# A change to a kernel

A Trainium2 kernel in raw Bass. Each change is traced through the code before it is run; then its result is given, and at the end why.

## The inputs

From the reference program:

~~~python
D_MODEL = 1024
BATCH = 1
SEQ = 128
DEPTH = 2
DEC_BATCH = 1
DEC_SEQ = 1024
PAST_LEN = 128
GRID_W = 64
EPS = 1e-6
N_BRANCH = 3
FN_WIDTH = D_MODEL // 4
FN_GROUPS = 4
POOL_WINDOWS = (2, 4, 8, 16)
POOL_WIDTH = D_MODEL // 4
POOL_GC = POOL_WIDTH // len(POOL_WINDOWS)
N_HEADS = 8
QK_NOPE = D_MODEL // 16
QK_ROPE = D_MODEL // 32
V_DIM = D_MODEL // 16
Q_RANK = D_MODEL // 4
KV_RANK = D_MODEL // 8
ATT_WIDTH = N_HEADS * V_DIM
ROPE_THETA = 10000.0
Q_BLOCK = 128
IN_SIZES = (FN_WIDTH, FN_WIDTH, POOL_WIDTH, POOL_WIDTH, Q_RANK, KV_RANK, QK_ROPE, ATT_WIDTH, N_BRANCH * D_MODEL)
IN_WIDTH = sum(IN_SIZES)
kernel_name = "hybrid_fourier_pool_mla_diffusion_step"
_drawn_inputs = setup_inputs
def setup_inputs(seed: int = 0) -> dict:
    key = jax.random.key(seed)
    ks = jax.random.split(key, 24)
    f32 = jnp.float32
    def nrm(k, shape, s):
        return jax.random.normal(k, shape, f32) * s
    return {
        'x_prompt': nrm(ks[0], (BATCH, SEQ, D_MODEL), 1.0),
        'x_sample': nrm(ks[1], (DEC_BATCH, DEC_SEQ, D_MODEL), 1.0),
        'cache_ckv': nrm(ks[2], (DEC_BATCH, DEPTH, PAST_LEN, KV_RANK), 1.0),
        'cache_krope': nrm(ks[3], (DEC_BATCH, DEPTH, PAST_LEN, QK_ROPE), 1.0),
        'c': nrm(ks[4], (DEC_BATCH, D_MODEL), 1.0),
        'c_ctx': nrm(ks[5], (D_MODEL,), 1.0),
        'norm_g': 1.0 + nrm(ks[6], (DEPTH, D_MODEL), 0.02),
        'w_mod': nrm(ks[7], (DEPTH, D_MODEL, 3 * D_MODEL), 0.5 * D_MODEL ** -0.5),
        'b_mod': nrm(ks[8], (DEPTH, 3 * D_MODEL), 0.01),
        'w_in': nrm(ks[9], (DEPTH, D_MODEL, IN_WIDTH), D_MODEL ** -0.5),
        'pool_w': nrm(ks[10], (DEPTH, len(POOL_WINDOWS), POOL_GC, POOL_GC), POOL_GC ** -0.5),
        'pool_scale': 1.0 + nrm(ks[11], (DEPTH, POOL_WIDTH), 0.02),
        'q_norm_g': 1.0 + nrm(ks[12], (DEPTH, Q_RANK), 0.02),
        'w_q_up': nrm(ks[13], (DEPTH, Q_RANK, N_HEADS * (QK_NOPE + QK_ROPE)), Q_RANK ** -0.5),
        'kv_norm_g': 1.0 + nrm(ks[14], (DEPTH, KV_RANK), 0.02),
        'w_kv_up': nrm(ks[15], (DEPTH, KV_RANK, N_HEADS * (QK_NOPE + V_DIM)), KV_RANK ** -0.5),
        'w_br_a': nrm(ks[16], (DEPTH, FN_WIDTH, D_MODEL), FN_WIDTH ** -0.5),
        'w_br_b': nrm(ks[17], (DEPTH, POOL_WIDTH, D_MODEL), POOL_WIDTH ** -0.5),
        'w_br_c': nrm(ks[18], (DEPTH, ATT_WIDTH, D_MODEL), ATT_WIDTH ** -0.5),
        'w_out': nrm(ks[19], (DEPTH, D_MODEL, D_MODEL), D_MODEL ** -0.5),
        'final_norm_g': 1.0 + nrm(ks[20], (D_MODEL,), 0.02),
    }
def setup_inputs(seed=0):
    import zlib
    import numpy as np
    out = dict(_drawn_inputs(seed))
    spreads = {}
    factors = {'cache_ckv': 8.0,
     'cache_krope': 8.0,
     'norm_g': 2.944,
     'b_mod': 3.979,
     'pool_scale': 8.0,
     'q_norm_g': 8.0,
     'w_q_up': 2.746,
     'kv_norm_g': 2.918,
     'final_norm_g': 2.947}
    for name, (base, spread) in spreads.items():
        noise = np.random.default_rng([zlib.crc32(name.encode()), seed]).standard_normal(out[name].shape)
        drawn = base * np.exp(spread * noise) if base else spread * noise
        out[name] = __import__('jax').numpy.asarray(drawn.astype(out[name].dtype))
    for name, factor in factors.items():
        out[name] = (out[name] * factor).astype(out[name].dtype)
    return out
~~~

## The kernel

This version passes the check below. Parts that the changes do not touch are left out, as marked.

~~~python
import numpy as np
from concourse import mybir
from concourse.alu_op_type import AluOpType as ALU
F32 = mybir.dt.float32
F32R = mybir.dt.float32r
ACT = mybir.ActivationFunctionType
AX = mybir.AxisListType
P = 128
D = 1024
DEPTH = 2
SEQ = 128
LAT = 1024
PAST = 128
TOK = LAT + SEQ
TT = TOK // P
# ... lines 16 to 19 left out
HEADS = 8
NOPE, ROPE, VDIM = 64, 32, 64
# ... lines 22 to 35 left out
def make_tables():
# ... lines 37 to 77 left out
    for g, w in enumerate(WINDOWS):
        rows = slice(64 * (g % 2), 64 * (g % 2) + 64)
        for e, (start, length) in enumerate(((0, LAT), (LAT - PAD, LAT), (0, SEQ), (SEQ - PAD, SEQ))):
# ... lines 81 to 83 left out
            edge[rows, g // 2, e] = w / (hi - lo + 1.0)
    return {"seq_dft": seq_dft, "chan_dft": chan, "rope_rows": rope_rows, "q_scale": q_scale,
            "edge": edge, "ident": np.eye(P), "vec_zero": np.zeros((P, 2, P))}
def bank_plan():
# ... lines 88 to 94 left out
    for l in range(DEPTH):
# ... lines 96 to 102 left out
        add(l, "attn", 6, 2, len(attention_items()))
        add(l, "score", 0, 5, HEADS * (3 * TT - 2))
        add(l, "mixed", 5, 1, HEADS * GROUPS)
# ... lines 106 to 110 left out
        if l == 0:
            add(l, "last", 6, 2, len(LATER) - later(GATE_ROWS)[0])
# ... lines 113 to 116 left out
    plan = {}
    for key, first, banks, count in phases:
        plan[key] = (first, banks, [used[first + i] for i in range(banks)])
        for i in range(banks):
            used[first + i] += len(range(i, count, banks))
    return plan
GATE_ROWS = 17
BRANCH_TILES = ((0, 2), (2, 4), (4, 8))
LATER = [(0, m) for m in range(16, 24)] + [(l, m) for l in range(1, DEPTH) for m in range(24)]
OUT_COLS = ((0, 256), (256, 640), (640, 1024))
OUT_TILES = ((4, 6), (0, 3), (3, 6))
OUT_DEST = (0, 1, 2, 3, 4, 5, 0, 1)
NORM_IN_OUT = {5: (0, 0, 3), 6: (0, 3, 6), 7: (0, 6, 8)}
NORM_IN_ROWS = {1: 1, 4: 2}
def later(u):
    units = 3 * KF - 2
    return range(len(LATER) * min(u, units) // units, len(LATER) * min(u + 1, units) // units)
def later_item(n):
# ... lines 135 to 141 stand in the diff
    return 1 if m % TT == 8 else 3
def score_item(m, c):
    h, j = divmod(m, TT)
    return h * (3 * TT - 2) + 3 * j + c
STEPS = TILES + 3
PE_STEP = (("turn", 0), ("score", 0), ("mix", 0), ("turn", 1), ("score", 1), ("mix", 1),
           ("turn", 2), ("score", 2), ("mix", 2))
DVE_STEP = (("beside", 0), ("unmix", 0), ("low", 0), ("sum", 0), ("max", 0), ("low", 1),
            ("max", 1), ("low", 2))
GATE_STEPS = (TILES - TT + 2, TILES - TT + 4)
BESIDE_STEPS = (1, 2, 3, 4, 5, 6)
def mix_slots(s):
    slots = [None, None, None]
    h, j = divmod(s, TT)
    if j in (3, 5, 7) and h < HEADS:
        slots[1], slots[2] = (h, (j - 3) // 2, (0, 1)), (h, (j - 3) // 2, (2, 3, 4))
    if j in (4, 6, 8) and h < HEADS:
        slots = [(h, (j - 4) // 2, (5,)), (h, (j - 4) // 2, (6, 7)), (h, (j - 4) // 2, (8,))]
# ... lines 160 to 168 stand in the diff
    h, j = divmod(s, TT)
    return (h // 2, j - 1) if h % 2 == 0 and 0 < h < HEADS and j in (1, 2) else None
def turned(m, c):
    if not 0 <= m < TILES:
        return None
    if parts(m) == 3:
        return c
# ... lines 176 to 182 stand in the diff
    h, j = divmod(s, TT)
    if j in BESIDE_STEPS and h + 1 < HEADS:
        n = BESIDE_STEPS.index(j)
        return [("qk"[n // 3], h + 1, n % 3)]
    return []
def attention_items():
    order = [(kind, 0, i) for kind in "kq" for i in range(3)]
    for s in range(STEPS):
        if 1 <= s <= TILES:
            order += [("t", s - 1, g) for g in range(parts(s - 1))]
        order += beside(s)
    return {key: n for n, key in enumerate(order)}
def hybrid_step(nc, x_prompt, x_sample, cache_ckv, cache_krope, c, c_ctx, norm_g, w_mod, b_mod, w_in,
                pool_w, pool_scale, q_norm_g, w_q_up, kv_norm_g, w_kv_up, w_br_a, w_br_b, w_br_c,
                w_out, final_norm_g, tab, y_prompt, y_sample, new_ckv, new_krope, park_hi, park_lo, rows_mid):
    plan = bank_plan()
    base = 16512
    class Region:
        def __init__(self, start, size):
            self.at, self.end = start, start + size
        def put(self, name, shape, dt=F32):
            t = nc.alloc_sbuf_tensor_at(name, [P] + shape, dt, offset=self.at)
            self.at += (4 * int(np.prod(shape)) + 31) // 32 * 32
            assert self.at <= self.end, name
            return t
# ... lines 208 to 213 left out
    def region(name):
        return Region(*starts[name])
    const = Region(at, 229344 - at)
    ident = const.put("ident", [P])
    kept_at = const.at
    q_scale = const.put("q_scale", [TOK])
    qtmp_at = const.at
    qtmp = const.put("q_value", [2, CH])
    ktmp = Region(qtmp_at, 4 * 2 * CH).put("key_value", [2 * CH])
    r = Region(qtmp_at, 1536)
    gq_rows = r.put("gq_rows", [QR])
    gkv_rows = r.put("gkv_rows", [KVR])
    pool_mat = const.put("pool_mat", [2, P])
    r = Region(kept_at, 4 * 2 * TOK)
    XB = r.put("branch_high_ab", [2, TOK], F32R)
    const.at = r.end
    gateB = Region(kept_at, 4 * 2 * TOK).put("gate_rows", [2, D])
    rope_at = const.at
# ... lines 232 to 243 stand in the diff
    vecT = const.put("vecT", [84])
    silu_c = const.put("silu_c", [KF, 2])
    ssq = const.put("ssq", [CT])
    root = const.put("root", [CT])
    rinv = const.put("rinv", [CT])
    lat_ssq = const.put("lat_ssq", [2 * TT])
    lat_root = const.put("lat_root", [2 * TT])
    lat_rinv = const.put("lat_rinv", [2 * TT])
    negmax = const.put("negmax", [2])
    partmax = const.put("partmax", [2, 4])
    partsum = const.put("partsum", [2, 4])
    rowsum = const.put("rowsum", [2])
    sum_inv = const.put("sum_inv", [2])
    BR = region("br").put("branch", [KF, TOK])
    BS = region("br").put("branch_split", [KF, TOK], F32R)
    windows = Region(starts["br"][0] + SZ_BR - 2 * 4 * POOLW, 2 * 4 * POOLW)
    winA = windows.put("winA", [POOLW])
    winB = windows.put("winB", [POOLW])
# ... lines 262 to 275 left out
    r = Region(dft_at, starts["xy"][0] + SZ_XY - dft_at)
    seq_dft = r.put("seq_dft", [9, 2 * P])
    chan_dft = r.put("chan_dft", [3, P])
    XR = r.put("spectrum", [2, 2, 6, P])
    H = region("r2").put("rows", [TT, D])
    Y = region("r2").put("merged", [KF, TOK])
    r = region("r2")
    atok = r.put("fourier_in", [TT, 256])
    qlat = r.put("qlat", [TT, QR])
    kvk = r.put("kvk", [KS, KVW])
    wkv_high = Region(r.at, 4 * HEADS * P).put("wkv_high", [HEADS, P], F32R)
    binp = r.put("pool_in", [2, POOLW])
    r = region("r2")
    PT = r.put("probsT", [2, 2, 9, 2 * P], F32R)
    ws_raw = region("ws").put("ws_raw", [2, 2, KF, P])
    r = region("raw")
    dft_sd = r.put("dft_sd", [8, 256])
    U = r.put("dft_u", [8, 256])
# ... lines 294 to 300 stand in the diff
    wkv = r.put("wkv", [HEADS, P])
    ckvT = r.put("ckvT", [KEYS], F32R)
    wq = r.put("wq_head", [2, 2, P], F32R)
    r = region("ws")
    qhat_low = r.put("qhat_low", [2, TOK], F32R)
    ckv_low = r.put("ckv_low", [KEYS], F32R)
    wq_low = r.put("wq_head_low", [2, 2, P], F32R)
    r = region("s")
    xhat = r.put("xhat", [CT, D])
    final_at = r.at
    vtmp = r.put("xn_value", [3, CH])
    finalB = Region(final_at, 4 * D).put("final_rows", [D])
    r = region("s")
    sig = r.put("sigmoids", [3, CH])
    prod = r.put("products", [2, CH])
    wbr_at = r.at
    wbr = r.put("branch_weights", [2, 4, P])
    wbr_high = r.put("branch_weights_high", [2, 4, P], F32R)
# ... lines 319 to 322 left out
    PS = nc.alloc_psum_tensor("ps", [P, 8, 512], F32)
    sems = {}
    def S(name):
        if name not in sems:
            sems[name] = nc.alloc_semaphore(name)
        return sems[name]
# ... lines 329 to 332 left out
    attn = attention_items()
# ... lines 334 to 341 left out
    def filled(eng, l, phase, n):
        b, use = item(l, phase, n)
        eng.wait_ge(bank_full[b], use + 1)
        return b
    def read_out(eng, l, phase, n):
        b, use = item(l, phase, n)
        eng.wait_ge(bank_free[b], use + 1)
# ... lines 349 to 385 left out
                       (l, "out", (u + 1) // 3 * TT + TT - 1))
        for d in range(6, 10):
            last_in[d] = (l, "out", 3 * TT - 1)
    arrivals = [0] * 4
    arrived_at = []
    for n, (srcs, _, _) in enumerate(units):
        arrivals[n % 4] += 16 * len(srcs)
        arrived_at.append(arrivals[n % 4])
    def split_dest(d):
        if d >= 6:
            return wlat[:, :, :, P * (d - 6):min(P * (d - 5), LATENT)]
        return bs[:, 4 + d if d < 2 else d - 2]
    def raw_unit(n):
        if n in in_place:
            return ws_raw[:, in_place[n], 1]
        return raw[:, n % 4, :, 0:units[n][0][0][2].shape[-1]]
    split_no = {u: k for k, (u, _, _) in enumerate(split_plan)}
    split_k = {key: split_no[n] for key, n in unit_at.items() if n in split_no}
# ... lines 404 to 416 stand in the diff
        for n in range(lo, hi):
            srcs = units[n][0]
            if n >= 4:
                _, k, release = units[n - 4]
                if k is not None:
                    sp.wait_ge(S("split_low"), k + 1)
                elif len(release) == 1:
                    sp.wait_ge(S("mod_sum"), release[0])
                else:
                    filled(sp, *release)
            for k0, k1, src in srcs:
                sp.dma_start(raw_unit(n)[:, k0:k1, :], src).then_inc(raw_in[n % 4], 16)
    def load_branch(sp, l, u):
        b3, j = divmod(u, KF)
        k0, k1 = BRANCH_TILES[b3]
        sp.dma_start(wbr[:, u % 2, 0:k1 - k0, :], wcols((w_br_a, w_br_b, w_br_c)[b3], l, j * P))\
            .then_inc(S(f"branch_in{u % 2}"), 16)
    def branch_high(k):
# ... lines 435 to 449 left out
    def _(sp):
# ... lines 451 to 472 left out
        for l in range(DEPTH):
# ... lines 474 to 501 left out
            filled(sp, l, "feat", 29)
            sp.dma_start(seq_dft[:], tab["seq_dft"]).then_inc(S("dft_in"), 16)
            sp.dma_start(chan_dft[:], tab["chan_dft"]).then_inc(S("dft_in"), 16)
            filled(sp, l, "attn", attn[("k", HEADS - 1, 2)])
            load_units(sp, unit_at[("gate", l, 0)], unit_at[("gate", l, 1)] + 1)
            for u in range(2):
                load_branch(sp, l, u)
            def back(full, parked, k0, k1, name, ch=None):
                sl = slice(0, TOK) if ch is None else slice(ch * CH, (ch + 1) * CH)
                sp.dma_start(full[:, k0:k1, sl].bitcast(F32), parked[:, k0:k1, sl]).then_inc(S(name), 16)
            filled(sp, l, "score", (HEADS - 1) * (3 * TT - 2) - 1)
            sp.wait_ge(S("v_ready"), HEADS * (l + 1))
            back(XH, park_hi, 0, KF, "xn_high_back")
            back(XL, park_lo, 3, 4, "xn_back")
            filled(sp, l, "score", HEADS * (3 * TT - 2) - 1)
            back(XL, park_lo, 0, 3, "xn_back")
            back(XL, park_lo, 4, 6, "xn_back")
            filled(sp, l, "attn", attn[("t", TILES - 2, 2)])
            for ch in range(NCH):
# ... lines 521 to 526 stand in the diff
                    load_branch(sp, l, u - 1)
                load_units(sp, at_unit, unit_at[("gate", l, u)] + 1)
                at_unit = max(at_unit, unit_at[("gate", l, u)] + 1)
            filled(sp, l, "branch", 3 * (3 * KF - 3) + 2)
            load_branch(sp, l, 3 * KF - 1)
            load_units(sp, at_unit, unit_at[("out", l, 4)] + 1)
            y_low_done(sp, l, NCH - 1)
            for t in range(TT):
                if l == 0:
                    src = xs[:, t, :] if t < 8 else x_prompt[0]
                else:
                    src = rows_mid[:, t, :]
                sp.dma_start(H[:, t, :], src).then_inc(S(f"rows_in{t // CT}"), 16)
            if l + 1 == DEPTH:
                sp.dma_start(finalB[:], final_norm_g.rearrange("(a d) -> a d", a=1).broadcast_to([P, D])).then_inc(S("final_in"), 16)
            hi = unit_at[("tok", l + 1, 3)] + 1 if l + 1 < DEPTH else len(units)
            load_units(sp, unit_at[("out", l, 5)], hi)
            if l + 1 < DEPTH:
                for t in range(TT):
# ... lines 546 to 555 left out
    def _(act):
# ... lines 557 to 596 left out
        read_out(act, 0, "vec", 0)
# ... lines 598 to 605 left out
        for l in range(DEPTH):
# ... lines 607 to 680 left out
            def exps(m, c):
                if c == 0:
                    act.wait_ge(S("negmax"), l * TILES + m + 1)
                    if m >= 2:
                        filled(act, l, "attn", attn[("t", m - 2, parts(m - 2) - 1)])
# ... lines 686 to 691 left out
            def turned_high(m, gg):
                h, j = divmod(m, TT)
                b = filled(act, l, "attn", attn[("t", m, gg)])
                if m == 0 and gg == 0:
                    act.wait_ge(S("stored"), 32 * (l + 1))
                if gg == 0:
                    if j < 8 and h * 4 + j // 2 >= 2:
                        hh, gr = divmod(h * 4 + j // 2 - 2, 4)
                        filled(act, l, "mixed", hh * GROUPS + gr)
                    if j == 8 and h:
                        filled(act, l, "mixed", h * GROUPS - 1)
                n = parts(m)
                ins = a.activation(turned_place(m, gg, 0), PS[:, b, 0:n * P].rearrange("p (k c) -> p k c", k=n), ACT.Copy)
                if gg == n - 1:
                    if j < 8 and j % 2 == 0 and h * 4 + j // 2 >= 2:
                        hh, gr = divmod(h * 4 + j // 2 - 2, 4)
                        act.wait_ge(S("gated"), (l * HEADS + hh) * GROUPS + gr + 1)
                    if j == 8 and h:
                        act.wait_ge(S("gated"), (l * HEADS + h) * GROUPS)
                    ins = a.activation(sums_place(m), PS[:, b, CH:CH + P], ACT.Copy)
# ... lines 712 to 718 stand in the diff
                rows = slice(VDIM * (hh % 2), VDIM * (hh % 2) + VDIM)
                lows = slice(VDIM * (1 - hh % 2), VDIM * (1 - hh % 2) + VDIM)
                a.activation(mixed_out[rows, 0:w], PS[lows, b, 0:w], ACT.Copy).then_inc(S("lifted"), 1)
            def beside_high(kind, h, i):
                if kind == "q":
                    sl = slice(i * CH, (i + 1) * CH)
                    read_out(act, l, "attn", attn[(kind, h, i)])
                    if h >= 2 and i == 0:
                        filled(act, l, "score", (h - 1) * (3 * TT - 2) - 1)
                    a.activation(qT[:, h % 2, 0, sl], qtmp[:, i % 2, :], ACT.Copy).then_inc(S("q_high"), 1)
                elif kind == "k":
                    b = filled(act, l, "attn", attn[(kind, h, i)])
                    c0, c1 = K_CHUNKS[i]
                    o = K_PLACES[i]
                    act.wait_ge(S("q_low"), (l * HEADS + h) * 3 + (3 if h else 0))
                    if i == 2:
                        act.wait_ge(S("k_low"), (l * HEADS + h) * 3 + 1)
                    elif l * HEADS + h:
                        act.wait_ge(S("k_low"), (l * HEADS + h) * 3)
                    a.activation(ktmp[0:NOPE, o:o + c1 - c0], PS[0:NOPE, b, 0:c1 - c0], ACT.Copy).then_inc(bank_free[b], 1)
# ... lines 739 to 745 stand in the diff
                    filled(act, l, "seq", 11)
                a.activation(vh[:, k0:k1, 0:4:3, :], pair_values(pair, k0, k1), ACT.Copy).then_inc(S("v_high"), 1)
            for i in range(3):
                beside_high("k", 0, i)
            values_high(0, 0)
            values_high(0, 1)
            for i in range(3):
                beside_high("q", 0, i)
            for s in range(STEPS):
                if s and mixed_in(s - 1):
                    lift(*mixed_in(s - 1))
                for c in range(3):
                    if turned(s - 1, c) is not None:
                        turned_high(s - 1, turned(s - 1, c))
                    if s < TILES and c < parts(s):
                        exps(s, c)
                    if c == 0 and s:
                        for it in beside(s - 1):
                            if it[0] == "q":
                                beside_high(*it)
                for it in beside(s):
                    if it[0] == "k":
                        beside_high(*it)
                if new_values(s):
# ... lines 770 to 776 stand in the diff
                k0, k1 = BRANCH_TILES[u // KF]
                act.wait_ge(S(f"branch_in{u % 2}"), 16 * (l * 3 * KF // 2 + u // 2 + 1))
                a.activation(wbr_high[:, u % 2, 0:k1 - k0, :], wbr[:, u % 2, 0:k1 - k0, :], ACT.Copy)\
                    .then_inc(S("wbr_high"), 1)
            act.wait_ge(S("q_low"), HEADS * 3 * (l + 1))
            branch_tile_high(0)
            branch_tile_high(1)
            branch_weights_high(0)
            def y_high(ch, j):
                sl = slice(ch * CH, (ch + 1) * CH)
                if ch == 0 and j == 0:
                    act.wait_ge(S("y_sum"), 48 * l + 45)
                if j == KF - 1:
                    act.wait_ge(S("y_sum"), 48 * l + 45 + ch + 1)
                a.activation(XH[:, j, sl], Y[:, j, sl], ACT.Copy).then_inc(S("y_high"), 1)
            for n in range(24):
                if n == KF:
                    filled(act, l, "branch", 3 * KF - 1)
                    branch_tile_high(2)
                    branch_tile_high(3)
                    act.wait_ge(S("gated"), HEADS * GROUPS * (l + 1))
# ... lines 798 to 806 left out
                for ch in range(NCH):
                    b = filled(act, l, "gate", 3 * n + ch)
                    if 3 * n + ch >= 3:
                        read_out(act, l, "branch", 3 * n + ch - 3)
# ... lines 811 to 840 left out
    def _(pool):
# ... lines 842 to 859 left out
        for l in range(DEPTH):
# ... lines 861 to 869 left out
            def pool_windows(kt, step):
# ... lines 871 to 873 left out
                if step == 0:
                    read_out(pool, l, "feat", 3 * kt + 2)
# ... lines 876 to 892 left out
            done = {"window": 6 * (l + 1), "q_low": l * HEADS * 3, "v_ready": l * HEADS, "gated": l * HEADS * GROUPS,
# ... lines 894 to 899 left out
            def values_low(pair, part):
                own_done()
                done["v_ready"] += 1
                pool.wait_ge(S("v_high"), l * HEADS + 2 * pair + part + 1)
                k0, k1 = VALUE_PARTS[part]
                g.tensor_tensor(vh[:, k0:k1, 1:3, :], pair_values(pair, k0, k1), vh[:, k0:k1, 0:4:3, :].bitcast(F32),
                                ALU.subtract).then_inc(S("v_ready"), 1)
            def q_low(h, i):
                own_done()
                done["q_low"] += 1
                pool.wait_ge(S("q_high"), (l * HEADS + h) * 3 + i + 1)
                sl = slice(i * CH, (i + 1) * CH)
                g.tensor_tensor(qT[:, h % 2, 1, sl], qtmp[:, i % 2, :], qT[:, h % 2, 0, sl].bitcast(F32), ALU.subtract)\
                    .then_inc(S("q_low"), 1)
            def k_split(h, i):
                own_done()
                n = (l * HEADS + h) * 3 + i
                done["k_low"] = n + 1
                read_out(pool, l, "attn", attn[("k", h, i)])
                c0, c1 = K_CHUNKS[i]
                x = ktmp[0:NOPE, K_PLACES[i]:K_PLACES[i] + c1 - c0]
                g.tensor_copy(kT[0:NOPE, h % 2, 0, c0:c1], x).then_inc(S("k_high"), 1)
                pool.wait_ge(S("k_high"), n + 1)
                g.tensor_tensor(kT[0:NOPE, h % 2, 1, c0:c1], x, kT[0:NOPE, h % 2, 0, c0:c1].bitcast(F32), ALU.subtract)\
                    .then_inc(S("k_low"), 1)
            def gated(hh, gr):
# ... lines 926 to 937 stand in the diff
                g.tensor_tensor(x, mixed_out[rows, 0:w], x, ALU.mult).then_inc(S("gated"), 1)
            pool.wait_ge(S("wkv_high"), l + 1)
            g.tensor_tensor(wkv_split[:], wkv[:], wkv_high[:].bitcast(F32), ALU.subtract).then_inc(S("wkv_low"), 1)
            read_out(pool, l, "feat", 29)
            for i in range(3):
                k_split(0, i)
            values_low(0, 0)
            values_low(0, 1)
            for i in range(3):
                q_low(0, i)
            own_done()
            done["kr_ready"] += 1
            for n in range(4):
                read_out(pool, l, "turn", 10 + n)
            g.tensor_copy(kT[NOPE:, 1, :, :], kT[NOPE:, 0, :, :].bitcast(F32)).then_inc(S("kr_ready"), 1)
            for s in range(STEPS):
                group = mixed_in(s)
                new = new_values(s)
                if new:
                    values_low(*new)
                if group:
                    gated(*group)
                for kind, hh, i in beside(s):
                    if kind == "q":
                        q_low(hh, i)
                    else:
                        k_split(hh, i)
# ... lines 965 to 974 left out
            def merged(u, ch):
                q = 3 * (u - KF) + ch
                sl = slice(ch * CH, (ch + 1) * CH)
                read_out(pool, l, "branch", 3 * u + ch)
                if u < 2 * KF:
                    read_out(pool, l, "branch", 3 * (u - KF) + ch)
# ... lines 981 to 996 left out
            for p in range(3):
                o0, o1 = OUT_COLS[p]
                for t in range(TT):
# ... lines 1000 to 1004 left out
                    read_out(pool, l, "out", n)
# ... lines 1006 to 1012 left out
    def _(dve):
# ... lines 1014 to 1033 left out
        def norm_dve(l, ch, f0=0, f1=KF):
            for f in range(f0, f1):
                n = ch * KF + f
                read_out(dve, l, "norm", n)
# ... lines 1038 to 1045 left out
        def later_modulation(n):
# ... lines 1047 to 1052 left out
            read_out(dve, 0, *later_item(n))
# ... lines 1054 to 1063 left out
                        v.tensor_scalar(acc, w, silu_c[:, k, cond:cond + 1], None, ALU.mult).then_inc(S("mod_sum"), 1)
# ... lines 1065 to 1075 left out
        read_out(dve, 0, "vec", 0)
# ... lines 1077 to 1085 left out
        read_out(dve, 0, "modt", 0)
        scales(0)
        norm_dve(0, 0)
        for l in range(DEPTH):
# ... lines 1090 to 1097 left out
            for t in range(TT):
                s = t if t < 8 else 9
                read_out(dve, l, "tok", TT + t)
# ... lines 1101 to 1135 left out
            def head_weights(h):
                u = h % 2
                if h >= 2:
                    filled(dve, l, "attn", attn[("q", h - 2, 2)])
# ... lines 1140 to 1162 left out
            def pool_edges(kt):
                dve.wait_ge(S("window"), 6 * l + (2 if kt == 0 else 6))
                for hf, wn in ((0, winA), (1, winB)):
                    rows = slice(64 * hf, 64 * hf + 64)
                    for e, o in enumerate((SAMPLE0, SAMPLE0 + LAT - PAD, PROMPT0, PROMPT0 + SEQ - PAD)):
                        ins = v.tensor_tensor(wn[rows, o:o + PAD], wn[rows, o:o + PAD], edge[rows, kt, e, :], ALU.mult)
                    ins.then_inc(S("edges"), 1)
                dve.wait_ge(S("edges"), 4 * l + 2 * kt + 2)
                for hf, wn in ((0, winA), (1, winB)):
                    rows = slice(64 * hf, 64 * hf + 64)
                    x = binp[rows, kt, PAD:POOLW - PAD]
                    v.scalar_tensor_tensor(x, wn[rows, PAD:POOLW - PAD], 1.0 / WINDOWS[2 * kt + hf], x, ALU.mult,
# ... lines 1175 to 1177 left out
            for n in range(6):
                kt, ch = n // 3, n % 3
                b = filled(dve, l, "pool", n)
                if n == 0:
                    read_out(dve, l, "feat", 6 * 3 - 1)
# ... lines 1183 to 1226 left out
            def query_values(h, i):
                b = filled(dve, l, "attn", attn[("q", h, i)])
# ... lines 1229 to 1235 left out
            for n in range(6):
                kt, part = n // 3, n % 3
# ... lines 1238 to 1240 left out
                if part == 0:
                    ins = v.tensor_tensor(z[:, 0:4, :], pb, z[:, 0:4, :], ALU.mult)
                elif part == 1:
# ... lines 1244 to 1256 left out
            def negmaxes(m):
                dve.wait_ge(S("partmax"), l * HEADS * (3 * TT - 2) + score_item(m, parts(m) - 1) + 1)
                if m >= 2:
                    read_out(dve, l, "score", score_item(m - 2, parts(m - 2) - 1))
                v.tensor_reduce(negmax[:, m % 2:m % 2 + 1], partmax[:, m % 2, 0:parts(m)], AX.X, ALU.max, negate=True)\
                    .then_inc(S("negmax"), 1)
            def turned_low(m, gg):
                b = filled(dve, l, "attn", attn[("t", m, gg)])
                dve.wait_ge(S("pt_high"), l * HEADS * (3 * TT - 2) + score_item(m, gg) + 1)
                n = parts(m)
                v.tensor_tensor(turned_place(m, gg, 1), PS[:, b, 0:n * P].rearrange("p (k c) -> p k c", k=n),
                                turned_place(m, gg, 0).bitcast(F32), ALU.subtract).then_inc(bank_free[b], 1)
            def sum_inverses(m):
                read_out(dve, l, "score", score_item(m, parts(m) - 1))
                g = l * TILES + m
                v.tensor_reduce(rowsum[:, m % 2:m % 2 + 1], partsum[:, m % 2, 0:parts(m)], AX.X, ALU.add)\
                    .then_inc(S("rowsum"), 1)
                dve.wait_ge(S("rowsum"), g + 1)
                if m >= 2:
                    filled(dve, l, "attn", attn[("t", m - 2, parts(m - 2) - 1)])
                v.reciprocal(sum_inv[:, m % 2:m % 2 + 1], rowsum[:, m % 2:m % 2 + 1]).then_inc(S("sum_inv"), 1)
# ... lines 1278 to 1284 stand in the diff
                v.tensor_tensor(mixed_out[rows, 0:w], PS[rows, b, 0:w], mixed_out[rows, 0:w], ALU.add)\
                    .then_inc(bank_free[b], 1)
            maxes(0, 0)
            maxes(0, 1)
            for s in range(STEPS):
                if s < TILES:
                    maxes(s, parts(s) - 1)
                    negmaxes(s)
                for what, c in DVE_STEP:
                    if what == "sum" and 1 <= s <= TILES:
                        sum_inverses(s - 1)
                    if what == "unmix" and s and mixed_in(s - 1):
                        unmix(*mixed_in(s - 1))
                    if what == "beside" and s:
                        for kind, hh, i in beside(s - 1):
                            if kind == "q":
                                query_values(hh, i)
                    if what == "max" and s + 1 < TILES and c < parts(s + 1) - 1:
                        maxes(s + 1, c)
                    if what == "low" and turned(s - 1, c) is not None:
                        turned_low(s - 1, turned(s - 1, c))
                h, j = divmod(s, TT)
# ... lines 1307 to 1313 stand in the diff
                dve.wait_ge(S("split_high"), k + 1)
                dve.wait_ge(S("split_low"), k)
                d = split_dest(dest)
                v.tensor_tensor(d[:, 1], raw_unit(n), d[:, 0].bitcast(F32), ALU.subtract).then_inc(S("split_low"), 1)
            def y_low(ch, j):
                sl = slice(ch * CH, (ch + 1) * CH)
                dve.wait_ge(S("y_high"), l * NCH * KF + Y_PIECES.index((ch, j)) + 1)
                v.tensor_tensor(XL[:, j, sl], Y[:, j, sl], XH[:, j, sl].bitcast(F32), ALU.subtract)\
                    .then_inc(S("y_low"), 1)
            def branch_tile_low(k):
                dve.wait_ge(S("br_high"), KF * l + k + 1)
                v.tensor_tensor(BS[:, k, :], BR[:, k, :], branch_high(k).bitcast(F32), ALU.subtract)\
                    .then_inc(S("br_low"), 1)
            def gated_product(u, ch):
                n = u * 3 + ch
                read_out(dve, l, "gate", n)
                b = filled(dve, l, "branch", n)
                if u < KF:
                    dst = Y[:, u, ch * CH:(ch + 1) * CH]
                else:
                    q = n - 3 * KF
                    if q >= 2:
                        dve.wait_ge(S("y_sum"), 48 * l + q - 1)
                    dst = prod[:, q % 2, :]
                v.tensor_tensor(dst, PS[:, b, 0:CH], sig[:, ch, :], ALU.mult).then_inc(bank_free[b], 1)
            for k in range(2):
                branch_tile_low(k)
            for u in range(3 * KF):
                if l == 0:
                    for n in (later(u - 1) if u else ()):
                        later_modulation(n)
                    for n in later(u):
                        mod_products(n)
                for k in {KF: (2, 3, 4), KF + 1: (5,), 2 * KF: (6, 7)}.get(u, ()):
                    branch_tile_low(k)
                if u == GATE_ROWS:
                    for n in range(4):
                        b = filled(dve, l, "gbc", n)
                        v.tensor_copy(gateB[:, n // 2, (n % 2) * 512:(n % 2) * 512 + 512], PS[:, b, :])\
                            .then_inc(bank_free[b], 1)
                if u < 3 * KF - 1:
                    for ch in range(NCH):
                        gated_product(u, ch)
            for ch in range(2):
                for j in range(KF - 1):
                    y_low(ch, j)
            split_low_beside(("out", l, 1))
            for ch, pieces in ((0, (0, 1, 2)), (1, (3, 4, 5)), (2, (6,))):
                gated_product(3 * KF - 1, ch)
                n = 9 * KF - 3 + ch
                read_out(dve, l, "branch", n)
                sl = slice(ch * CH, (ch + 1) * CH)
# ... lines 1366 to 1370 left out
            for n in range(4):
                read_out(dve, l, "gbc", n)
# ... lines 1373 to 1395 left out
    def _(pe):
        mm = nc.tensor.matmul
        def three_pass(out, wh, wl, xh, xl, first, last):
            mm(out, wh, xh, start=first, stop=False)
            mm(out, wh, xl, start=False, stop=False)
            return mm(out, wl, xh, start=False, stop=last)
        def mod_item(m):
# ... lines 1403 to 1405 left out
            for k in range(KF):
                ins = mm(PS[0:2, b, 0:P], silu_c[:, k, :], raw[:, nu % 4, k, :], start=(k == 0), stop=(k == KF - 1))
# ... lines 1408 to 1428 left out
        for m in range(10, 16):
            read_out(pe, 0, "mod", m)
# ... lines 1431 to 1434 left out
        for l in range(DEPTH):
# ... lines 1436 to 1457 left out
            def pool_products():
                pe.wait_ge(S("small_in"), SMALL * (l + 1))
                for n in range(6):
# ... lines 1461 to 1463 left out
                    for cond, c0, c1 in cond_parts(ch):
                        o = SAMPLE0 + ch * CH if cond == 0 else PROMPT0 - c0
                        ins = mm(PS[:, b, c0:c1], pool_mat[:, kt, :], binp[:, kt, o + c0:o + c1], start=True, stop=True)
# ... lines 1467 to 1488 left out
            for s in range(KS):
                if s % CT == 0:
                    read_out(pe, l, "turn", s // CT)
# ... lines 1492 to 1497 left out
            for n in range(12):
# ... lines 1499 to 1502 left out
                if r in (0, 4):
                    ins = mm(out, U[:, r // 4, ks], seq_dft[:, 6 + r // 4, :], start=True, stop=True)
                elif r == 5:
                    ins = mm(out, atok[:, 8, ks], seq_dft[:, 8, :], start=True, stop=True)
                else:
                    mm(out, U[:, 2 * r, ks], seq_dft[:, r - 1, :], start=True, stop=False)
                    ins = mm(out, U[:, 2 * r + 1, ks], seq_dft[:, r + 2, :], start=False, stop=True)
                ins.then_inc(bank_full[b], 1)
            turn_keys(10, KVW - P)
            def beside_pe(kind, h, i):
                it = attn[(kind, h, i)]
                b = pe_takes(pe, l, "attn", it)
                if kind == "q":
# ... lines 1516 to 1518 left out
                    for k in range(2):
                        if h == 0:
                            read_out(pe, l, "turn", 4 + 3 * k + i)
# ... lines 1522 to 1532 left out
            for n in range(10, 12):
                read_out(pe, l, "seq", n)
            cd, sd, nsd = chan_dft[:, 0, :], chan_dft[:, 1, :], chan_dft[:, 2, :]
            for n in range(6):
                kt, part = n // 3, n % 3
                b = pe_takes(pe, l, "chan", n)
                if part == 0:
                    mm(PS[:, b, :], cd, XR[:, kt, 0, 0:4, :], start=True, stop=False)
                    ins = mm(PS[:, b, :], sd, XR[:, kt, 1, 0:4, :], start=False, stop=True)
                elif part == 1:
                    for q in range(4):
                        out = PS[:, b, q * P:(q + 1) * P]
                        mm(out, cd, XR[:, kt, 0, 4 - q, :], start=True, stop=False)
                        ins = mm(out, nsd if q else sd, XR[:, kt, 1, 4 - q, :], start=False, stop=True)
                else:
                    mm(PS[:, b, 0:P], cd, XR[:, kt, 0, 5, :], start=True, stop=False)
                    ins = mm(PS[:, b, 0:P], sd, XR[:, kt, 1, 5, :], start=False, stop=True)
                ins.then_inc(bank_full[b], 1)
            def scores(m, c):
# ... lines 1552 to 1554 left out
                if j == 0 and c == 0:
                    pe.wait_ge(S("k_low"), (l * HEADS + h) * 3 + 3)
                    for n in (range(10, 14) if h == 0 else ()):
                        read_out(pe, l, "turn", n)
                    if h == 1:
                        pe.wait_ge(S("kr_ready"), l + 1)
                u = h % 2
                qs = slice(j * P, (j + 1) * P)
                ks = slice(9 * P, 10 * P) if j == 8 else slice(c * CH, (c + 1) * CH)
                b = pe_takes(pe, l, "score", score_item(m, c))
                three_pass(PS[:, b, 0:P if j == 8 else CH], qT[:, u, 0, qs], qT[:, u, 1, qs], kT[:, u, 0, ks],
                           kT[:, u, 1, ks], True, True).then_inc(bank_full[b], 1)
            def turn(m, gg):
                read_out(pe, l, "score", score_item(m, gg))
                b = pe_takes(pe, l, "attn", attn[("t", m, gg)])
                for q in range(parts(m)):
                    ins = nc.tensor.transpose(PS[:, b, q * P:(q + 1) * P],
                                              (P0, P1)[m % 2][:, (3 * gg + q) * P:(3 * gg + q + 1) * P], ident[:])
                if gg == parts(m) - 1:
                    pe.wait_ge(S("sum_inv"), l * TILES + m + 1)
                    ins = nc.tensor.transpose(PS[:, b, CH:CH + P], sum_inv[:, m % 2:m % 2 + 1].broadcast_to([P, P]), ident[:])
                ins.then_inc(bank_full[b], 1)
            def mix(hh, gr, kts):
# ... lines 1578 to 1600 stand in the diff
            for c in range(3):
                scores(0, c)
            def gate_high(ch):
                if ch == 0:
                    pe.wait_ge(S("split_low"), split_k[("gate", l, 0)] + 1)
                    pe.wait_ge(S("xn_high_back"), 16 * (l + 1))
                b = pe_takes(pe, l, "gate", ch)
                for part in range(2):
                    for k in range(KF):
                        mm(PS[:, b, 0:CH], bs[:, 4, part, k, :], XH[:, k, ch * CH:(ch + 1) * CH],
                           start=(part == 0 and k == 0), stop=False)
            def gate_low(ch):
                b = item(l, "gate", ch)[0]
                for k in range(KF):
                    ins = mm(PS[:, b, 0:CH], bs[:, 4, 0, k, :], XL[:, k, ch * CH:(ch + 1) * CH], start=False,
                             stop=(k == KF - 1))
                ins.then_inc(bank_full[b], 1)
            for s in range(STEPS):
# ... lines 1619 to 1708 left out
~~~

## The check

Each version is built for the chip and then run in the instruction-level simulator with its race detector on. The run must end, and the outputs must be finite and agree with the reference within bounds. A version can fail by a data race, a semaphore race, a deadlock, NaN or inf, wrong values, a read of memory that it has not written, or a refusal by the build. The simulator fills memory that was never written with NaN and refuses most reads of bytes that still belong to an earlier tile.

## Change 1, to the kernel above

~~~diff
--- before.py
+++ after.py
@@ -135,7 +135,7 @@
     n0 = later(GATE_ROWS)[0]
     return ("later", n) if n < n0 else ("last", n - n0)
 TILES = HEADS * TT
-GROUPS = 5
+GROUPS = 4
 K_CHUNKS = ((0, 512), (512, 768), (768, 1280))
 K_PLACES = (0, 512, 0)
 def parts(m):
@@ -160,9 +160,7 @@
     if h and j == 0:
         slots[1], slots[2] = (h - 1, 3, (0, 1)), (h - 1, 3, (2, 3, 4))
     if h and j == 1:
-        slots = [(h - 1, 3, (5,)), (h - 1, 3, (6, 7)), (h - 1, 3, (8,))]
-    if h and j == 2:
-        slots[1] = (h - 1, 4, (0,))
+        slots = [(h - 1, 3, (5,)), (h - 1, 3, (6, 7)), (h - 1, 3, (8, 9))]
     return slots
 VALUE_PARTS = ((0, 9), (9, 10))
 def new_values(s):
@@ -176,7 +174,7 @@
     return 0 if c == 2 else None
 def mixed_in(s):
     for slot in mix_slots(s):
-        if slot and (slot[2][-1] == 8 or slot[1] == 4):
+        if slot and slot[2][-1] >= 8:
             return slot[:2]
     return None
 def beside(s):
@@ -232,12 +230,12 @@
     rope = const.put("rope", [2, 8, ROPE])
     rot_tmp = const.put("rot_tmp", [8, ROPE])
     r = Region(rope_at, 3072)
-    rinvT = r.put("sum_inv_rows", [2, 2 * P])
-    mixed_out = r.put("mixed_out", [2 * P])
+    rinvT1 = r.put("sum_inv_rows_odd", [3 * P])
+    mixed_out = r.put("mixed_out", [3 * P])
     r = Region(rope_at, 3072)
     mod_sums = r.put("mod_sums", [2, 2, P])
     mod_pair = r.put("mod_pair", [2])
-    rinvTp = const.put("sum_inv_prompt", [P])
+    PTp_high = const.put("probsT_prompt_high", [P], F32R)
     edge = const.put("edge", [2, 4, PAD])
     modT = const.put("modT", [2, 24, 2])
     scaleT = const.put("scaleT", [KF, 2])
@@ -294,7 +292,8 @@
     r = region("raw")
     P1 = r.put("probs1", [TOK])
     vh = r.put("head_values", [KS, 4, VDIM], F32R)
-    PTp = r.put("probsT_prompt", [2, P], F32R)
+    PTp_low = r.put("probsT_prompt_low", [P], F32R)
+    rinvT0 = r.put("sum_inv_rows_even", [2 * P])
     r = region("s")
     wq_raw = r.put("wq_raw", [2, HEADS * (NOPE + ROPE)])
     wkv_split = Region(r.at, 4 * HEADS * P).put("wkv_split", [HEADS, P], F32R)
@@ -404,13 +403,15 @@
     def turned_place(m, gg, part):
         h, j = divmod(m, TT)
         if j == 8:
-            return PTp[:, part:part + 1, :]
+            return (PTp_high, PTp_low)[part][:].rearrange("p (k c) -> p k c", k=1)
         return PT[:, (j // 2) % 2, part, 3 * gg:3 * gg + 3, (j % 2) * P:(j % 2) * P + P]
     def pair_values(pair, k0, k1):
         return V[:, k0:k1, pair * P:(pair + 1) * P].rearrange("p k (h v) -> p k h v", h=2)
     def sums_place(m):
         j = m % TT
-        return rinvTp[:] if j == 8 else rinvT[:, (j // 2) % 2, (j % 2) * P:(j % 2) * P + P]
+        if j == 8:
+            return rinvT1[:, 2 * P:3 * P]
+        return (rinvT0, rinvT1)[(j // 2) % 2][:, (j % 2) * P:(j % 2) * P + P]
     def arrived(eng, n):
         eng.wait_ge(raw_in[n % 4], arrived_at[n])
     def load_units(sp, lo, hi):
@@ -521,6 +522,7 @@
                 back(XL, park_lo, 6, KF, f"xn_back{ch}", ch)
             at_unit = unit_at[("gate", l, 1)] + 1
             filled(sp, l, "mixed", HEADS * GROUPS - 1)
+            sp.wait_ge(S("gated"), HEADS * GROUPS * (l + 1) - 1)
             for u in range(2, 3 * KF):
                 if u > 2:
                     filled(sp, l, "branch", 3 * (u - 3) + 2)
@@ -712,7 +714,7 @@
                 ins.then_inc(S("pt_high"), 1)
             def lift(hh, gr):
                 G = hh * GROUPS + gr
-                w = 2 * P if gr < 4 else P
+                w = 2 * P if gr < 3 else 3 * P
                 b = filled(act, l, "mixed", G)
                 if l * HEADS * GROUPS + G:
                     act.wait_ge(S("gated"), l * HEADS * GROUPS + G)
@@ -739,7 +741,7 @@
             def values_high(pair, part):
                 k0, k1 = VALUE_PARTS[part]
                 if pair:
-                    filled(act, l, "mixed", 2 * pair * GROUPS - 2 + part)
+                    filled(act, l, "mixed", 2 * pair * GROUPS - 1)
                 else:
                     for n in (KS - 2, KS - 1):
                         read_out(act, l, "val", n)
@@ -770,7 +772,6 @@
                     values_high(*new_values(s))
                 if s in GATE_STEPS:
                     split_high(("gate", l, GATE_STEPS.index(s)))
-            lift(*mixed_in(STEPS - 1))
             def branch_tile_high(k):
                 a.activation(branch_high(k), BR[:, k, :], ACT.Copy).then_inc(S("br_high"), 1)
             def branch_weights_high(u):
@@ -926,12 +927,12 @@
                 own_done()
                 done["gated"] += 1
                 G = hh * GROUPS + gr
-                w = 2 * P if gr < 4 else P
+                w = 2 * P if gr < 3 else 3 * P
                 rows = slice(VDIM * (hh % 2), VDIM * (hh % 2) + VDIM)
                 x = BR[rows, 4 + hh // 2, gr * 2 * P:gr * 2 * P + w]
-                m, gg = (hh * TT + 2 * gr + 1, 2) if gr < 4 else (hh * TT + 8, 0)
+                m, gg = (hh * TT + 2 * gr + 1, 2) if gr < 3 else (hh * TT + 8, 0)
                 pool.wait_ge(S("pt_high"), l * HEADS * (3 * TT - 2) + score_item(m, gg) + 1)
-                sums = rinvT[rows, gr % 2, :] if gr < 4 else rinvTp[rows, :]
+                sums = (rinvT0, rinvT1)[gr % 2][rows, 0:w]
                 g.tensor_tensor(x, sums, x, ALU.mult).then_inc(S("scaled"), 1)
                 pool.wait_ge(S("scaled"), l * HEADS * GROUPS + G + 1)
                 read_out(pool, l, "mixed", G)
@@ -1278,7 +1279,7 @@
             def unmix(hh, gr):
                 G = hh * GROUPS + gr
                 g = l * HEADS * GROUPS + G
-                w = 2 * P if gr < 4 else P
+                w = 2 * P if gr < 3 else 3 * P
                 b = filled(dve, l, "mixed", G)
                 dve.wait_ge(S("lifted"), g + 1)
                 rows = slice(VDIM * (hh % 2), VDIM * (hh % 2) + VDIM)
@@ -1307,7 +1308,6 @@
                 if j == 7 and h + 2 < HEADS:
                     head_weights(h + 2)
                     head_weights_low(h + 2)
-            unmix(*mixed_in(STEPS - 1))
             def split_low_beside(key):
                 k = split_k[key]
                 n, dest, _ = split_plan[k]
@@ -1578,23 +1578,22 @@
                 G = hh * GROUPS + gr
                 if kts[0] == 0:
                     pe_takes(pe, l, "mixed", G)
-                    if gr in (0, 4):
-                        pe.wait_ge(S("v_ready"), l * HEADS + 2 * (hh // 2) + (1 if gr == 0 else 2))
-                w = 2 * P if gr < 4 else P
+                    if gr == 0:
+                        pe.wait_ge(S("v_ready"), l * HEADS + 2 * (hh // 2) + 1)
                 b = item(l, "mixed", G)[0]
                 for kt in kts:
                     if kt % 3 == 0:
-                        for j in ((2 * gr, 2 * gr + 1) if gr < 4 else (8,)):
-                            read_out(pe, l, "attn", attn[("t", hh * TT + j, kt // 3)])
-                    if gr < 4:
-                        sl, xh, xl = kt, PT[:, gr % 2, 0, kt, :], PT[:, gr % 2, 1, kt, :]
+                        for j in ((2 * gr, 2 * gr + 1) if kt < 9 else (8,)):
+                            read_out(pe, l, "attn", attn[("t", hh * TT + j, kt // 3 if kt < 9 else 0)])
+                    if kt < 9:
+                        out, xh, xl = PS[:, b, 0:2 * P], PT[:, gr % 2, 0, kt, :], PT[:, gr % 2, 1, kt, :]
                     else:
-                        sl, xh, xl = 9, PTp[:, 0, :], PTp[:, 1, :]
-                    last = kt == 8 or gr == 4
-                    vhl = vh[:, sl, 2 * (hh % 2):2 * (hh % 2) + 2, :].rearrange("p a v -> p (a v)")
-                    mm(PS[:, b, 0:w], vhl, xh, start=(kt == 0 or gr == 4), stop=False)
-                    ins = mm(PS[:, b, 0:w], vhl, xl, start=False, stop=last)
-                if last:
+                        pe.wait_ge(S("v_ready"), l * HEADS + 2 * (hh // 2) + 2)
+                        out, xh, xl = PS[:, b, 2 * P:3 * P], PTp_high[:], PTp_low[:]
+                    vhl = vh[:, kt, 2 * (hh % 2):2 * (hh % 2) + 2, :].rearrange("p a v -> p (a v)")
+                    mm(out, vhl, xh, start=kt in (0, 9), stop=False)
+                    ins = mm(out, vhl, xl, start=False, stop=kt >= 8)
+                if kts[-1] == (8 if gr < 3 else 9):
                     ins.then_inc(bank_full[b], 1)
             for i in range(3):
                 beside_pe("q", 0, i)
~~~

### Trace

1. Hunks in order.
- `GROUPS` goes 5 to 4; the prompt tile joins group 3.
- `mix_slots` gives (8, 9) at j == 1 and drops the j == 2 slot. `mixed_in` tests `>= 8`.
- The `rope_at` overlay becomes `rinvT1` [3P] plus `mixed_out` [3P]. `PTp_high` replaces `rinvTp` in const.
- Region "raw": `PTp_low` [P] and `rinvT0` [2P] replace `PTp`.
- `turned_place` and `sums_place` follow the new names.
- SP gains a wait on `gated`.
- `lift`, `gated` and `unmix` take width 3P for gr 3.
- `values_high` waits for the last group in both parts.
- The trailing `lift` and `unmix` go.
- `mix` writes columns 2P:3P of bank 5 for kt 9.

2. Space. The overlay holds 1536 + 1536 = 3072 of 3072 bytes. In raw: 4608 (`P1`) + 10240 (`vh`) + 512 + 1024 = 16384. The same region holds `dft_sd` and `U` at 8192 each, so at least 16384 bytes exist. `PTp_high` takes the 512 bytes of `rinvTp`. All of it fits, the raw region with nothing to spare on that bound.

3. Step schedule, head 0: group 0 at j = 3 and 4, group 1 at 5 and 6, group 2 at 7 and 8, group 3 at s = 9 (slots 1, 2) and s = 10 as (5), (6, 7), (8, 9). `mixed_in(10)` gives (0, 3). For head 7, s = 72 starts group 3 and s = 73 ends it. `STEPS` = 75, so s = 74 runs `lift(*mixed_in(73))` and `unmix(*mixed_in(73))` inside the loops. `mixed_in(74)` is None, so the deleted trailing calls had to go. Counts are 32 per layer on `lifted`, `scaled`, `gated` and the mixed bank.

4. PE for group 3. kt = 0, 3, 6 wait for tiles 6 and 7; kt = 9 satisfies `kt % 3 == 0` and waits for tile 8, part 0. `pe.wait_ge(S("v_ready"), ... + 2)` covers `vh` slot 9. The one `bank_full` increment sits on the last kt 9 matmul because `kts[-1] == 9`. Does start at kt 9 harm columns 0:256? The Trainium skill's PSUM page says the first flag clears written-bits of the whole bank, not its data. The kt 0 to 8 group has ended, and nothing adds to it later. Width 384 fits the 512-column bank.

5. Is `vh` replaced too soon? For pair 1, `values_high` at s = 19 waits for mixed item 7, head 1's group 3, issued by PE at s = 19. That group needs only the old `vh` and `v_ready` 2. PE needs bank 5 free of item 6, which `unmix` gives at s = 18. Pool's `values_low` at s = 19 waits for ACT, ACT for PE, and PE for neither. No cycle forms.

6. Reuse of the probability and sum buffers. At j == 8 of head h, `turned_high` waits for mixed `h * GROUPS - 1` before writing `PTp_high`; `turned_low` follows through `pt_high`. Sums for j == 8 go to `rinvT1[:, 256:384]` after `gated` reaches `(l*HEADS+h)*GROUPS`. For the other tiles, `divmod(h*4 + j//2 - 2, 4)` names the previous group of the same parity: head 1, j = 0 yields head 0 group 2, which used `rinvT0`; j = 2 yields group 3, which used `rinvT1`. Group 3's read of `rinvT1[rows, 0:384]` follows `pt_high` of tile 8, posted after tiles 6, 7 and 8.

7. `rinvT0` lies at raw bytes 15360 to 16384, over the end of `U`. Its first write is at m = 0 on ACT, after `values_high(0, ...)`, which has `filled(act, l, "seq", 11)`: the PE reads of `U` are over. At the end, its last reader is group 30 (head 7, gr 2). The added `sp.wait_ge(S("gated"), HEADS * GROUPS * (l + 1) - 1)` is 31 for layer 0, which includes group 30. Raw slot 3 may then be loaded.

8. `mixed_out` now starts at overlay byte 1536. `lift` G waits for `gated` >= G, `unmix` G for `lifted` G+1, and the second Pool multiply for `read_out` mixed G. Within attention the order holds. `BR` columns 768 to 1152 match TOK = 1152.

9. The third occupant of the overlay is `mod_sums` [2, 2, P], bytes 0 to 2048, with `mod_pair` from 2048. In layer 0, `later(0)` = range(0, 32*1//22) = range(0, 1), so DVE runs `mod_products(0)` at u = 0, straight after `branch_tile_low(0)` and `(1)`. What orders it behind Pool's last `gated`? Before the change, bytes 0 to 2048 were exactly `rinvT`, last read by group 38. DVE's `unmix(39)` had waited for `lifted` 40, which needed `gated` 39, so those reads were over. The last group read `rinvTp`, outside the overlay.

10. Now group 31 reads `rinvT1[rows, 0:384]`, bytes 0 to 1536, in its `scaled` multiply. DVE's `unmix(31)` proves only `gated` >= 31, that is group 30. Nothing in `unmix(31)` waits for `scaled` 32. The final multiply of group 31 also reads `mixed_out` from byte 1536, and starts only after `unmix(31)`. `branch_tile_low` waits only for `br_high`, whose ACT stream waits for `q_low`, not for the last `gated`. The raw arrival is ordered behind the SP wait of 31, again one short. ACT's wait for all gated groups comes at n == KF, far later than u = 0.

11. So the printed lines leave DVE's `mod_sums` write unordered against Pool's reads of `rinvT1` and `mixed_out` on partitions 64 to 127. The exact slice of `acc` and any wait inside `mod_products` and `later_modulation` are left out. `mod_pair` already overlapped the old `mixed_out`, so an unprinted wait for the last gated group is possible; none is printed.

12. Rope data for layer 1 returns only after layer 0's branch phase, which includes ACT's full `gated` wait, so that overlay use looks ordered.

13. Weighing. Schedule, counts, banks and space close. The one open place is the overlay with `mod_sums`, where the old implicit order through `lifted` falls one group short. If no unseen wait covers it, the first failure would be a data race near the end of layer 0's attention. Values would likely stay right, as the Pool multiplies are short beside the raw load. The forecast is a data race, held with moderate confidence because the deciding function bodies are left out.

Verdict before the run: it fails with a data race (chance of passing: 46 in 100).

### Result

The version failed with a data race.

~~~text
RaceCondition: Single-core race (core 0)
WRITE(mod_sums_62) without proper synchronization with prior op READ(sum_inv_rows_odd_60) which is Pool instruction #189, but this WRITE is only synchronized with Pool instructions through #188.
Prior Instruction I-6124 :  PL TensorTensor wait:S[pt_high]>=200 out=[dt.float32@branch_81_set+598656:[[9216, 64], [1, 384]]] in=[dt.float32@sum_inv_rows_odd_60_set+24576:[[384, 64], [1, 384]], dt.float32@branch_81_set+598656:[[9216, 64], [1, 384]]] op=AluOpType.mult  update:S[scaled]++1
Current Instruction I-10069 : DVE TensorScalarPtr wait:S[raw_in2]>=144 out=[dt.float32@mod_sums_62_set:[[512, 128], [1, 128]]] in=[dt.float32@raw_88_set+2048:[[4096, 128], [1, 128]], dt.float32@silu_c_69_set:[[16, 128], [1, 1]]] op0=AluOpType.mult reverse0=False op1=AluOpType.bypass reverse1=False apply_transpose=False is_tensor_scalar_addr=False is_scalar_tensor_tensor=False is_tensor_tensor_scan=False negate_second_output=False  update:S[mod_sum]++1
~~~

## Trying a fix

Step 10 found it: `pt_high` >= 200, 8 heads of 25, and 384 columns mark group 31's read as Pool instruction #189. DVE is synchronized only through #188. A wait for `gated` 32 before `mod_products(0)` also covers that group's later `mixed_out` read.

~~~diff
--- before.py
+++ after.py
@@ -1339,4 +1339,5 @@
             for k in range(2):
                 branch_tile_low(k)
+            dve.wait_ge(S("gated"), HEADS * GROUPS * (l + 1))
             for u in range(3 * KF):
                 if l == 0:
~~~

The `gated` increment of group 31 follows its reads of both `rinvT1` and `mixed_out`, so the wait orders every `mod_sums` and `mod_pair` write behind them. Pool needs only `unmix(31)` from DVE, which precedes the wait, so no printed cycle forms. Layer 1 continues the count to 64. No space changes. The remaining risk is a second race, most likely over rope data or raw buffers, hidden by the first. Chance of passing: 86 in 100.

The patched version passed the check.

The pass confirms that waiting for `gated` 32 orders DVE's `mod_sums` write behind group 31, and that no second race was hidden in the simulator's run; the patched version was not run on a chip. It cures the fault, and the change stays whole. It adds more order than needed: the wait also stands in layer 1, where the printed `if l == 0:` keeps `mod_products` from running. That every later `mod_sums` and `mod_pair` write follows the wait is read from the printed call places, since the bodies of `mod_products` and `later_modulation` are left out.

## Why change 1 failed

The deciding rule, from the message and the code, is that a write to overlaid bytes must be ordered, directly or through a chain, behind every earlier read of those bytes. Before the change the last group's sums lay in `rinvTp`, outside the overlay, so for `mod_sums` an order one group short was enough. By the Trainium skill's architecture page, engines run independently and unsynchronised access is a real hazard, so a chip could also write early; this was not run there.

The trace in hindsight. The forecast was right. Steps 9 and 10 decided it: the old wait chain, then the count one group short.

Step 12 rested on left-out lines about the rope data's return, and step 10's remark that the raw arrival is ordered behind the SP wait rested on an unprinted load place. Step 5's "PE for neither" is too strong: `unmix` of item 6, which frees the bank for PE, waits for `lifted` from ACT, and that `lift` waits for `gated` from Pool. Those waits belong to earlier work, so they close no cycle.

The doubt in step 11 is settled for the failing version: no unseen wait covered `mod_sums`. Step 10's second overlap, the final multiply's read of `mixed_out` from byte 1536 against `mod_sums` up to 2048, is not named by the message; the patched version's wait orders it too.

To carry over. When a change moves the last group's operand into an overlaid region, count which group the next tenant's writer has really been ordered behind; a chain that proves all but the last group is enough only while the last group reads none of the bytes that the writer replaces.
